# A change to a kernel

A Trainium2 kernel in Tile for eight cores. Each change is traced through the code before it is run; then its result is given, and at the end why.

## The inputs

From the reference program:

~~~python
D_MODEL = 1024
BATCH = 1
SEQ = 1024
DEPTH = 2
HEAD_DIM = 64
D_MIX = D_MODEL
N_Q_HEADS = 8
N_KV_HEADS = 2
GQA_GROUP = N_Q_HEADS // N_KV_HEADS
ATTN_W = N_Q_HEADS * HEAD_DIM
KV_W = N_KV_HEADS * HEAD_DIM
N_SG_HEADS = 4
SG_W = N_SG_HEADS * HEAD_DIM
SG_CHUNK = 128
N_CONV_GROUPS = 4
CONV_W = N_CONV_GROUPS * HEAD_DIM
CONV_K = 3
D_FF = 2816
Q_BLOCK = 128
GRID_W = 64
ROPE_THETA = 10000.0
AXIS_DIM = HEAD_DIM // 2
EPS = 1e-6
PROJ_SPLITS = (ATTN_W, KV_W, KV_W, SG_W, SG_W, CONV_W, CONV_W, CONV_W)
PROJ_W = sum(PROJ_SPLITS)
kernel_name = "hybrid_parallel_heads_encoder"
_drawn_inputs = setup_float32
def setup_float32(seed: int = 0) -> dict:
    key = jax.random.key(0)
    ks = jax.random.split(key, 16)
    f32 = jnp.float32
    nrm = lambda k, shape, s: jax.random.normal(k, shape, f32) * s
    res_scale = (2.0 * DEPTH) ** -0.5
    return {
        "x": jax.random.normal(ks[0], (BATCH, SEQ, D_MODEL), f32),
        "norm1_g": 1.0 + nrm(ks[1], (DEPTH, D_MODEL), 0.02),
        "w_in": nrm(ks[2], (DEPTH, D_MODEL, PROJ_W), D_MODEL ** -0.5),
        "q_norm_g": 1.0 + nrm(ks[3], (DEPTH, HEAD_DIM), 0.02),
        "k_norm_g": 1.0 + nrm(ks[4], (DEPTH, HEAD_DIM), 0.02),
        "sg_norm_g": 1.0 + nrm(ks[5], (DEPTH, SG_W), 0.02),
        "sg_w": nrm(ks[6], (DEPTH, N_SG_HEADS, SG_CHUNK, SG_CHUNK), 0.5 * SG_CHUNK ** -0.5),
        "sg_b": 1.0 + nrm(ks[7], (DEPTH, N_SG_HEADS, SG_CHUNK), 0.1),
        "conv_w": nrm(ks[8], (DEPTH, CONV_K, CONV_W), CONV_K ** -0.5),
        "w_out": nrm(ks[9], (DEPTH, D_MIX, D_MODEL), D_MIX ** -0.5 * res_scale),
        "norm2_g": 1.0 + nrm(ks[10], (DEPTH, D_MODEL), 0.02),
        "ffn_w_up": nrm(ks[11], (DEPTH, D_MODEL, 2 * D_FF), D_MODEL ** -0.5),
        "ffn_conv_w": nrm(ks[12], (DEPTH, CONV_K, 2 * D_FF), CONV_K ** -0.5),
        "ffn_w_down": nrm(ks[13], (DEPTH, D_FF, D_MODEL), D_FF ** -0.5 * res_scale),
    }
def setup_float32(seed=0):
    import zlib
    import numpy as np
    out = dict(_drawn_inputs(seed))
    spreads = {}
    factors = {'norm1_g': 3.778,
     'q_norm_g': 32.478,
     'k_norm_g': 34.12,
     'sg_norm_g': 40.319,
     'norm2_g': 18.286,
     'sg_b': 4.008}
    for name, (base, spread) in spreads.items():
        noise = np.random.default_rng([zlib.crc32(name.encode()), seed]).standard_normal(out[name].shape)
        drawn = base * np.exp(spread * noise) if base else spread * noise
        out[name] = __import__('jax').numpy.asarray(drawn.astype(out[name].dtype))
    for name, factor in factors.items():
        out[name] = (out[name] * factor).astype(out[name].dtype)
    return out
def setup_inputs():
    return {k: jnp.asarray(v).astype(jnp.bfloat16) for k, v in setup_float32(0).items()}
~~~

## The kernel

This version passes the check below.

~~~python
import numpy as np
from concourse import mybir, bass
from concourse.libnrt import get_dma_mask_from_physical, logical_to_physical_core_id, PhysicalAddress
from concourse.masks import make_identity
BF = mybir.dt.bfloat16
F32 = mybir.dt.float32
ACT = mybir.ActivationFunctionType
ALU = mybir.AluOpType
AX = mybir.AxisListType
GROUPS = [list(range(8))]
EPS = 1e-6
P = 128
T = 128
NF = 11
PE, DVE, ACTE, SP, PL = mybir.EngineType.PE, mybir.EngineType.DVE, mybir.EngineType.Activation, mybir.EngineType.SP, mybir.EngineType.Pool
EXPSET, SILUSET = "natural_log_exp_and_others", "silu_and_others"
def input_shard_spec():
    return {
        "x": (None, ("core_a", "core_b", "hbm"), None),
        "ffn_w_down": (None, "hbm", None),
    }
def _rope_tables():
    seq = np.arange(1024)
    row = (seq // 64).astype(np.float32)
    col = (seq % 64).astype(np.float32)
    inv = (1.0 / (np.float32(10000.0) ** (np.arange(16, dtype=np.float32) * np.float32(2.0) / np.float32(32)))).astype(np.float32)
    ar = (row[:, None] * inv[None, :]).astype(np.float32)
    ac = (col[:, None] * inv[None, :]).astype(np.float32)
    cr, sr, c_c, s_c = np.cos(ar), np.sin(ar), np.cos(ac), np.sin(ac)
    C = np.concatenate([cr, cr, c_c, c_c], axis=1)
    S = np.concatenate([-sr, sr, -s_c, s_c], axis=1)
    return np.concatenate([C, S], axis=1).astype(np.float32)
def _partner(arm):
    rank = arm.logical % 8
    ph = logical_to_physical_core_id(arm.logical - rank + (rank ^ 1), arm.node_id_4, trn_type="TRN2")
    return rank, PhysicalAddress.from_phys(ph, arm.node_id_4), get_dma_mask_from_physical(arm.pa.phys, ph)
def kernel(tc, ins, outs):
    nc = tc.nc
    out = outs[0][0]
    tab = nc.inline_tensor(_rope_tables(), name="rope_tab")
    cst = tc.alloc_tile_pool(name="cst", bufs=1)
    wp = tc.alloc_tile_pool(name="wp", bufs=1)
    sb = tc.alloc_tile_pool(name="sb", bufs=1)
    ps = tc.alloc_tile_pool(name="ps", bufs=1, space=bass.MemoryType.PSUM)
    with tc.manual_schedule(engines={PE, DVE, ACTE, SP, PL}):
        _body(tc, nc, ins, out, tab, cst, wp, sb, ps)
    for p_ in (ps, sb, wp, cst):
        p_.release()
def _body(tc, nc, ins, out, tab, cst, wp, sb, ps):
    V, A, G, S, TE = nc.vector, nc.scalar, nc.gpsimd, nc.sync, nc.tensor
    SYNC = mybir.DependencyInfo(mybir.DependencyClass.Sync, mybir.DependencyReason.DATA)
    def big(name):
        return ps.tile([P, 1024], F32, name=name, tag="big", bufs=2)
    def small(name, dt=F32):
        return ps.tile([P, 512], dt, name=name, tag="sm", bufs=3)
    def upslot(j):
        return small("pus") if j < 3 else pob("pup") if j == 3 else big("pub")
    def pob(name):
        return ps.tile([P, 512], F32, name=name, tag="po", bufs=1)
    loads = []
    def load(dst, src, gate=None):
        i = S.dma_start(out=dst, in_=src)
        if len(loads) >= 3:
            tc.add_manual_dep(i.ins, loads[-3].ins.name, SYNC, reason="load window")
        if gate is not None:
            tc.add_manual_dep(i.ins, gate.ins.name, SYNC, reason="load gate")
        loads.append(i)
    def w_in(l, c0, c1, k0=0, k1=8):
        return ins["w_in"][l].rearrange("(k p) n -> p k n", p=P)[:, k0:k1, c0:c1]
    WCOL = {"kv": (512, 768), "cv": (1280, 2048), "q": (0, 512), "sg": (768, 1280)}
    def load_in(l, nm, parts, gate=None):
        c0, c1 = WCOL[nm]
        t = wp.tile([P, 8, c1 - c0], BF, name="w" + nm)
        st = 8 // parts
        for j in range(parts):
            load(t[:, j * st:(j + 1) * st, :], w_in(l, c0, c1, j * st, (j + 1) * st), gate)
        return t
    def load_o(l, gate=None):
        t = wp.tile([P, 8, 1024], BF, name="wo")
        for a in (4, 6, 0, 2):
            load(t[:, a:a + 2, :], ins["w_out"][l].rearrange("(k p) n -> p k n", p=P)[:, a:a + 2, :], gate)
        return t
    groups = [(0, 3), (3, 6), (6, 9), (9, 11)]
    half = None
    def load_u(l, gi, gate=None, gate1=None):
        a, b = groups[gi]
        t = wp.tile([P, 8, 2, (b - a) * 128], BF, name=f"wu{gi}")
        for s in range(2):
            load(t[:, :, s, :],
                 ins["ffn_w_up"][l].rearrange("(k p) n -> p k n", p=P)[:, :, bass.ds(half * 1408 + (2816 * s + a * 128), (b - a) * 128)],
                 gate if s == 0 else (gate1 or gate))
        return t
    def load_d(l, gate=None):
        t = wp.tile([P, NF, 1024], BF, name="wd")
        for a, b in ((0, 3), (3, 6), (6, 9), (9, 11)):
            load(t[:, a:b, :], ins["ffn_w_down"][l].rearrange("(k p) n -> p k n", p=P)[:, a:b, :], gate)
        return t
    A.preload_act_table_set(EXPSET)
    junk = cst.tile([P, 512], BF, name="junk")
    V.memset(junk[:], 0.0)
    xin = sb.tile([P, 1024], BF, name="xin")
    S.dma_start(out=xin[:], in_=ins["x"][0])
    gn = {}
    def load_g(j):
        nm = ("norm1_g", "norm2_g")[j % 2]
        gn[j] = sb.tile([P, 1024], BF, name=f"gn{j % 2}")
        S.dma_start(out=gn[j][:], in_=ins[nm][j // 2:j // 2 + 1, :].to_broadcast([P, 1024]))
    load_g(0)
    W = {"kv": load_in(0, "kv", 1)}
    gqk = cst.tile([P, 2, 2, 64], BF, name="gqk")
    for j, nm in enumerate(("k_norm_g", "q_norm_g")):
        S.dma_start(out=gqk[:, j], in_=ins[nm][:, :].unsqueeze(0).to_broadcast([P, 2, 64]))
    rt = cst.tile([P, 128], F32, name="rt")
    A.dma_start(out=rt[:], in_=tab[bass.ds(A.partition_id() * 128, 128), :])
    W["q"] = load_in(0, "q", 2)
    W["sg"] = load_in(0, "sg", 2)
    sgg = cst.tile([P, 2, 256], BF, name="sgg")
    S.dma_start(out=sgg[:], in_=ins["sg_norm_g"][:, :].unsqueeze(0).to_broadcast([P, 2, 256]))
    rows = cst.tile([P, P], BF, name="rows")
    sgw = sb.tile([P, 8, P], BF, name="sgw", tag="pT", bufs=3)
    sgb = cst.tile([1, 1024], BF, name="sgb")
    one = cst.tile([1, 64], BF, name="one")
    V.memset(one[:], 1.0)
    frow = sb.tile([44, 6, P], BF, name="frow", tag="t1", bufs=2)
    def load_consts(gate):
        i = S.dma_start(out=rows[0:12, :], in_=ins["conv_w"].rearrange("l t (c f) -> (l t c) f", f=128))
        tc.add_manual_dep(i.ins, gate.ins.name, SYNC, reason="load gate")
        S.dma_start(out=sgb[:], in_=ins["sg_b"].rearrange("l h f -> (l h f)").unsqueeze(0))
        S.dma_start(out=sgw[:], in_=ins["sg_w"].rearrange("l h p q -> p (l h) q"))
    half = S.partition_id() % 2
    ident = cst.tile([P, P], BF, name="ident")
    make_identity(nc, ident[:])
    epsc = cst.tile([P, 1], F32, name="epsc")
    G.memset(epsc[:], EPS)
    KA = sb.tile([P, 8, 2, 128], BF, name="KA")
    qTas = [sb.tile([P, 8, 128], BF, name=f"qTa{j}") for j in range(2)]
    VB = sb.tile([P, 8, 130], BF, name="VB")
    HBs = [sb.tile([P, 10, 2, 8], BF, name=f"HB{j}") for j in range(2)]
    V.memset(KA[64:128, :, :, :], 0.0)
    V.memset(qTas[0][64:128, :, :], 0.0)
    kT = sb.tile([66, 2, 128], BF, name="kT")
    V.memset(kT[64:66, :, :], 1.0)
    for HB in HBs:
        G.memset(HB[:, 0], 0.0)
        G.memset(HB[:, 9], 0.0)
    vs = sb.tile([P, 130], BF, name="vs")
    G.memset(vs[:], 1.0)
    def tables(l):
        r = {}
        for j, nh, f in ((0, 2, 0.125), (1, 8, 1.0)):
            g = sb.tile([P, 64], F32, name=f"g{j}", bufs=1)
            G.tensor_scalar_mul(g[:], gqk[:, j, l, :], f)
            C = sb.tile([P, nh, 64], F32, name=f"CT{j}", bufs=1)
            Sn = sb.tile([P, nh, 64], F32, name=f"ST{j}", bufs=1)
            G.tensor_tensor(C[:], g[:].unsqueeze(1).to_broadcast([P, nh, 64]), rt[:, 0:64].unsqueeze(1).to_broadcast([P, nh, 64]), ALU.mult)
            g4 = g[:].rearrange("p (a b f) -> p a b f", a=2, b=2)
            r4 = rt[:, 64:128].rearrange("p (a b f) -> p a b f", a=2, b=2)
            s5 = Sn[:].rearrange("p h (a b f) -> p h a b f", a=2, b=2)
            for b in range(2):
                G.tensor_tensor(s5[:, 0, :, b, :], g4[:, :, 1 - b, :], r4[:, :, b, :], ALU.mult)
            n = 1
            while n < nh:
                G.tensor_copy(Sn[:, n:2 * n, :], Sn[:, 0:n, :])
                n *= 2
            r[j] = (C, Sn)
        return r
    RT = tables(0)
    cols = cst.tile([P, 12], F32, name="cols")
    fcol = cst.tile([P, 12, NF], F32, name="fcol")
    sgT = cst.tile([P, 8, P], BF, name="sgT")
    def const_a():
        pt = small("ptc", BF)
        TE.transpose(pt[:, 0:12], rows[0:12, :], ident[0:12, 0:12])
        V.tensor_copy(cols[:], pt[:, 0:12])
    def const_w():
        for l in range(2):
            pt = small("ptw", BF)
            for h in range(4):
                TE.transpose(pt[:, h * 128:(h + 1) * 128], sgw[:, l * 4 + h, :], ident[:])
            A.copy(sgT[:, l * 4:l * 4 + 4, :].rearrange("p h q -> p (h q)"), pt[:])
    def const_b():
        pt = small("ptf", BF)
        for j in range(6):
            TE.transpose(pt[:, j * 44:(j + 1) * 44], frow[:, j, :], ident[0:44, 0:44])
        V.tensor_copy(fcol[:], pt[:, 0:264].rearrange("p (a b c) -> p a b c", a=12, b=2)[:, :, bass.ds(pid % 2, 1), :].rearrange("p a o c -> p a (o c)"))
    def warm(n):
        t = small("warm")
        for _ in range(n):
            TE.matmul(t[:], junk[:, 0:128], junk[:], start=True, stop=True)
    def rsq(ss, n, d, name):
        r = sb.tile([P, n], F32, name=name, bufs=2)
        A.activation(r[:], ss, ACT.Ln, scale=1.0 / d, bias=epsc[:])
        A.activation(r[:], r[:], ACT.Exp, scale=-0.5)
        return r
    def norm_T(src, gi, dst, pre=None, nwarm=0):
        ss = sb.tile([P, 2], F32, name="ssn", bufs=2)
        hn = sb.tile([P, 1024], BF, name="hn")
        for hf in range(2):
            c = slice(hf * 512, hf * 512 + 512)
            if pre is not None:
                pre(hf)
            A.activation(hn[:, c], src[hf], ACT.Square, accum_out=ss[:, hf:hf + 1])
        st = sb.tile([P, 1], F32, name="sst", bufs=2)
        V.tensor_tensor(st[:], ss[:, 0:1], ss[:, 1:2], ALU.add)
        rs = rsq(st[:], 1, 1024, "rsn")
        if nwarm:
            warm(nwarm)
        for hf in range(2):
            c = slice(hf * 512, hf * 512 + 512)
            V.scalar_tensor_tensor(hn[:, c], src[hf], rs[:], gn[gi][:, c], ALU.mult, ALU.mult)
            pt = small("ptn", BF)
            for k in range(4):
                kk = hf * 4 + k
                TE.transpose(pt[:, k * 128:(k + 1) * 128], hn[:, kk * 128:(kk + 1) * 128], ident[:])
            (A.copy if hf == 0 else V.tensor_copy)(dst[:, hf * 4:hf * 4 + 4, :], pt[:].rearrange("p (k t) -> p k t", k=4))
    def rope_a(src, nh, tb, h0, eng=None):
        eng = eng or V
        C, Sn = tb
        t1 = sb.tile([P, 4, 64], F32, name="t1", tag="t1", bufs=2)
        t2 = sb.tile([P, 4, 64], F32, name="t2", bufs=2)
        V.tensor_tensor(t1[:, 0:nh, :], src, C[:, h0:h0 + nh, :], ALU.mult)
        v5 = lambda ap: ap.rearrange("p h (a b f) -> p (h a) b f", a=2, b=2)
        for b in range(2):
            V.tensor_tensor(v5(t2[:, 0:nh, :])[:, :, b, :], v5(src)[:, :, 1 - b, :], v5(Sn[:, h0:h0 + nh, :])[:, :, b, :], ALU.mult)
        eng.tensor_tensor(t1[:, 0:nh, :], t1[:, 0:nh, :], t2[:, 0:nh, :], ALU.add)
        return t1
    def rope_b(t1, nh, rs, dst, eng=None):
        (eng or V).tensor_tensor(dst, t1[:, 0:nh, :], rs.unsqueeze(2).to_broadcast([P, nh, 64]), ALU.mult)
    def share_edges(src):
        hb = sb.tile([P, 2, 8], BF, name="hb", bufs=2)
        V.tensor_copy(hb[:], src.rearrange("p k w -> p w k"))
        return hb
    def edges(HB, p0):
        return HB[:].rearrange("p r w k -> p (r w) k")[:, bass.ds(p0 * 2 + 1, 2, 3), :]
    Wf = {}
    xres, xparts = xin, [xin]
    pid = None
    warm(13)
    for l in range(2):
        hTe = sb.tile([P, 8, 130], BF, name="hTe")
        with tc.collective(replica_groups=GROUPS, shared_outs=[HBs[0][:], KA[0:66], VB[:]], sems=2, alternate_barrier_sems=True) as cc:
            norm_T([xres[:, 0:512], xres[:, 512:1024]], 2 * l, hTe[:, :, 1:129], nwarm=10 * l)
            hb = share_edges(hTe[:, :, 1:129:127])
            inc = cc.remote_dma_broadcast_einops(HBs[0][:, 1:9], hb[:], remote_sem=cc.sems[0], repeat="R p w k -> S p R w k")
            cc.wait_inc(cc.sems[0], inc, acquire=[HBs[0][:]])
            pk = small("pk")
            for k in range(8):
                TE.matmul(pk[:, 0:256], hTe[:, k, 1:129], W["kv"][:, k, :], start=(k == 0), stop=(k == 7))
            pq = small("pq")
            for k in range(8):
                TE.matmul(pq[:], hTe[:, k, 1:129], W["q"][:, k, :], start=(k == 0), stop=(k == 7))
            pk3 = pk[:, 0:128].rearrange("p (h d) -> p h d", h=2)
            sq = sb.tile([P, 512], F32, name="sq")
            A.activation(sq[:, 0:128], pk[:, 0:128], ACT.Square)
            ssk = sb.tile([P, 2], F32, name="ssk")
            V.tensor_reduce(ssk[:], sq[:, 0:128].rearrange("p (h d) -> p h d", h=2), AX.X, ALU.add)
            rk = rsq(ssk[:], 2, 64, "rk")
            t1 = rope_a(pk3, 2, RT[0], 0)
            A.copy(vs[:].rearrange("p (g f) -> p g f", g=2)[:, :, 0:64], pk[:, 128:256].rearrange("p (g f) -> p g f", g=2))
            kn = sb.tile([P, 2, 64], BF, name="kn")
            rope_b(t1, 2, rk[:], kn[:])
            ptk = small("ptk", BF)
            for g in range(2):
                TE.transpose(ptk[0:64, g * 128:(g + 1) * 128], kn[:, g, :], ident[:])
            V.tensor_copy(kT[0:64].rearrange("p g t -> p (g t)"), ptk[0:64, 0:256])
            if l == 1:
                V.tensor_copy(hTe[:, :, 0:130:129].rearrange("p k w -> p w k"), edges(HBs[0], pid))
            inc = cc.remote_dma_broadcast_einops(KA[0:66, :, :, :], kT[:], remote_sem=cc.sems[1], repeat="R p g t -> S p R g t")
            inc += cc.remote_dma_broadcast_einops(VB[:], vs[:], remote_sem=cc.sems[1], repeat="R p f -> S p R f")
            cc.wait_inc(cc.sems[1], inc, acquire=[KA[0:66], VB[:]])
        if l == 0:
            V.memset(qTas[1][64:128, :, :], 0.0)
            pid = V.partition_id()
            pxr = (pid // 2) * 2 + (pid + 1) % 2
        if l == 1:
            xh = sb.tile([P, 1024], BF, name="xh", tag="D")
            xl = sb.tile([P, 1024], BF, name="xl", tag="RB")
            A.copy(xh[:], xres[:])
            G.tensor_tensor(xl[:], xres[:], xh[:], ALU.subtract)
            xparts = [xh, xl]
        qTa = qTas[l]
        qa = sb.tile([P, 8, 64], BF, name="qa")
        pq3 = pq[:].rearrange("p (h d) -> p h d", h=8)
        sq = sb.tile([P, 512], F32, name="sq")
        A.activation(sq[:], pq[:], ACT.Square)
        ssq8 = sb.tile([P, 8], F32, name="ssq8")
        V.tensor_reduce(ssq8[:], sq[:].rearrange("p (h d) -> p h d", h=8), AX.X, ALU.add)
        rq = rsq(ssq8[:], 8, 64, "rq")
        tq = [rope_a(pq3[:, 0:4, :], 4, RT[1], 0)]
        rope_b(tq[0], 4, rq[:, 0:4], qa[:, 0:4, :])
        tq.append(rope_a(pq3[:, 4:8, :], 4, RT[1], 4, G))
        rope_b(tq[1], 4, rq[:, 4:8], qa[:, 4:8, :], G)
        Hs = sb.tile([P, 2, 8, 130], BF, name="Hs")
        blk2 = tc.collective(replica_groups=GROUPS, shared_outs=[Hs[:, 0], HBs[1][:]], sems=1, alternate_barrier_sems=True)
        cc2 = blk2.__enter__()
        G.memset(Hs[:, 1, :, 0:130:129], 0.0)
        mixT = sb.tile([P, 8, 128], BF, name="mixT")
        st_ = {}
        def sg1():
            pg = small("pg")
            for k in range(8):
                TE.matmul(pg[:], hTe[:, k, 1:129], W["sg"][:, k, :], start=(k == 0), stop=(k == 7))
            jk = sb.tile([P, 256], F32, name="jk", tag="sq")
            ssv = sb.tile([P, 1], F32, name="ssv")
            A.activation(jk[:], pg[:, 256:512], ACT.Square, accum_out=ssv[:])
            rv = rsq(ssv[:], 1, 256, "rv")
            su = sb.tile([P, 256], F32, name="su")
            A.copy(su[:], pg[:, 0:256])
            vn = sb.tile([P, 256], BF, name="vn")
            V.scalar_tensor_tensor(vn[:], pg[:, 256:512], rv[:], sgg[:, l, :], ALU.mult, ALU.mult)
            st_["su"], st_["vn"] = su, vn
        def sg2():
            pm = small("pm")
            for h in range(4):
                TE.matmul(pm[:, h * 64:(h + 1) * 64], sgT[:, l * 4 + h, :], st_["vn"][:, h * 64:(h + 1) * 64], start=True, stop=False)
                TE.matmul(pm[:, h * 64:(h + 1) * 64], sgb[:, (l * 4 + h) * 128:(l * 4 + h + 1) * 128], one[:], start=False, stop=True)
            go = sb.tile([P, 256], BF, name="go")
            V.tensor_tensor(go[:], pm[:, 0:256], st_["su"][:], ALU.mult)
            st_["go"] = go
        def sg3():
            ptg = small("ptg", BF)
            for c in range(2):
                TE.transpose(ptg[:, c * 128:(c + 1) * 128], st_["go"][:, c * 128:(c + 1) * 128], ident[:])
            A.copy(mixT[:, 4:6, :].rearrange("p c t -> p (c t)"), ptg[:, 0:256])
        def halo():
            V.tensor_copy(hTe[:, :, 0:130:129].rearrange("p k w -> p w k"), edges(HBs[0], pid))
        def cv(c):
            pc = small("pc")
            for j, (f, lo, hi) in enumerate(((2 + c, 0, 130), (4 + c, 0, 130), (c, 1, 129))):
                for k in range(8):
                    TE.matmul(pc[:, j * 130:j * 130 + hi - lo], W["cv"][:, k, f * 128:(f + 1) * 128], hTe[:, k, lo:hi], start=(k == 0), stop=(k == 7))
            cs = sb.tile([P, 388], F32, name="cs", bufs=2)
            A.copy(cs[:], pc[:, 0:388])
            z = sb.tile([P, 130], F32, name="z", bufs=2)
            G.tensor_tensor(z[:], cs[:, 0:130], cs[:, 130:260], ALU.mult)
            wc = [cols[:, l * 6 + t3 * 2 + c:1 + l * 6 + t3 * 2 + c] for t3 in range(3)]
            ca = sb.tile([P, 128], F32, name="ca", bufs=2)
            G.tensor_scalar_mul(ca[:], z[:, 1:129], wc[1])
            st_[f"cv{c}"] = (cs, z, ca, wc)
        def cvb(c):
            cs, z, ca, wc = st_[f"cv{c}"]
            V.scalar_tensor_tensor(ca[:], z[:, 0:128], wc[0], ca[:], ALU.mult, ALU.add)
            V.scalar_tensor_tensor(ca[:], z[:, 2:130], wc[2], ca[:], ALU.mult, ALU.add)
            G.tensor_tensor(mixT[:, 6 + c, :], ca[:], cs[:, 260:388], ALU.mult)
        def qt(g):
            ptq = small("ptq", BF)
            for h in range(4):
                TE.transpose(ptq[0:64, h * 128:(h + 1) * 128], qa[:, g * 4 + h, :], ident[:])
            A.copy(qTa[0:64, g * 4:g * 4 + 4, :].rearrange("p h t -> p (h t)"), ptq[0:64, :])
        if l == 0:
            sg1()
        else:
            cv(0)
            cv(1)
        qt(0)
        if l == 0:
            warm(2)
        hl, pTs, po_, gate1 = {}, {}, {}, []
        def att_a(h):
            g = h // 4
            s1 = big("s1")
            for hf in range(2):
                i = TE.matmul(s1[:, hf * 512:(hf + 1) * 512], qTa[:, h, :], KA[:, hf * 4:hf * 4 + 4, g, :], start=True, stop=True)
                gate1.append(i)
            nm = sb.tile([P, 1], F32, name="nm", bufs=3)
            V.tensor_reduce(nm[:], s1[:], AX.X, ALU.max, negate=True)
            hl[h] = sb.tile([P, 2], BF, name="hl", bufs=3)
            G.tensor_copy(hl[h][:, 0:1], nm[:])
            G.tensor_tensor(hl[h][:, 1:2], nm[:], hl[h][:, 0:1], ALU.subtract)
        def att_b(h):
            pta = small("pta", BF)
            TE.transpose(pta[0:2, 0:128], hl[h][:], ident[:])
            A.copy(qTa[64:66, h, :], pta[0:2, 0:128])
        def att_c(h):
            g = h // 4
            pTs[h] = sb.tile([P, 8, 128], BF, name="pT", bufs=3)
            for hf in range(2):
                s2 = small("s2")
                for r in range(4):
                    TE.matmul(s2[:, r * 128:(r + 1) * 128], KA[:, hf * 4 + r, g, :], qTa[:, h, :], start=True, stop=True)
                A.activation(pTs[h][:, hf * 4:hf * 4 + 4, :].rearrange("p r t -> p (r t)"), s2[:], ACT.Exp)
        def att_d(h):
            g, h4 = h // 4, h % 4
            if h4 == 0:
                po_[g] = pob("po")
            for r in range(8):
                TE.matmul(po_[g][:, h4 * 65:(h4 + 1) * 65], pTs[h][:, r, :], VB[:, r, g * 65:(g + 1) * 65], start=(r == 0), stop=(r == 7))
        aos = {}
        def fin_a(g):
            po4 = po_[g][:, 0:260].rearrange("p (h f) -> p h f", h=4)
            rec = sb.tile([P, 4], F32, name="rec", bufs=2)
            V.reciprocal(rec[:], po4[:, :, 64])
            aos[g] = sb.tile([P, 256], BF, name="ao", bufs=2)
            V.tensor_tensor(aos[g][:].rearrange("p (h f) -> p h f", h=4), po4[:, :, 0:64], rec[:].unsqueeze(2).to_broadcast([P, 4, 64]), ALU.mult)
        def fin_b(g):
            pto = small("pto", BF)
            for c in range(2):
                TE.transpose(pto[:, c * 128:(c + 1) * 128], aos[g][:, c * 128:(c + 1) * 128], ident[:])
            A.copy(mixT[:, g * 2:g * 2 + 2, :].rearrange("p c t -> p (c t)"), pto[:, 0:256])
        def late(f, *a):
            return lambda: f(*a)
        if l == 0:
            fill = {1: [late(qt, 1)], 3: [halo, const_a], 6: [const_w], 7: [sg2], 8: [sg3], 9: [late(cv, 0)], 10: [late(cv, 1)], 11: [late(cvb, 0), late(cvb, 1)]}
        else:
            fill = {1: [late(qt, 1)], 2: [late(cvb, 0)], 3: [late(cvb, 1)], 7: [sg1], 9: [sg2], 10: [sg3]}
        for s in range(12):
            if s < 8:
                att_a(s)
            if 0 <= s - 3 < 8:
                att_c(s - 3)
            if 0 <= s - 2 < 8:
                att_b(s - 2)
            if s > 8:
                for f in fill.get(s, ()):
                    f()
            if 0 <= s - 4 < 8:
                att_d(s - 4)
            if s == 7:
                fin_a(0)
            if s == 8:
                fin_b(0)
            if s == 0 and l == 0:
                load_consts(gate1[0])
                W["cv"] = load_in(0, "cv", 2, gate1[0])
                W["o"] = load_o(0)
                load_g(1)
                S.dma_start(out=frow[:], in_=ins["ffn_conv_w"].rearrange("l t (c f) -> c (l t) f", f=128))
            if s == 0 and l == 1:
                W["o"] = load_o(1, gate1[0])
                Wf["u0"] = load_u(1, 0)
            if s <= 8:
                for f in fill.get(s, ()):
                    f()
        fin_a(1)
        px = [big("px0")[:, 0:512], big("px1")[:, 0:512]]
        order = [4, 5, 0, 1, 6, 7, 2, 3] if l == 0 else [6, 7, 0, 1, 4, 5, 2, 3]
        def oproj(ks):
            for hf in range(2):
                for k in ks:
                    TE.matmul(px[hf], mixT[:, k, :], W["o"][:, k, hf * 512:(hf + 1) * 512], start=False, stop=(k == 3))
        for hf in range(2):
            for i, r in enumerate(xparts):
                TE.matmul(px[hf], ident[:], r[:, hf * 512:(hf + 1) * 512], start=(i == 0), stop=False)
        oproj(order[0:4])
        fin_b(1)
        oproj(order[4:6])
        oproj(order[6:8])
        x1 = sb.tile([P, 1024], F32, name="x1")
        if l == 0:
            Wf["u0"] = load_u(0, 0)
        norm_T(px, 2 * l + 1, Hs[:, 1, :, 1:129], nwarm=8)
        if l == 0:
            const_b()
        hb = share_edges(Hs[:, 1, :, 1:129:127])
        for hf in range(2):
            A.copy(x1[:, hf * 512:(hf + 1) * 512], px[hf])
        A.preload_act_table_set(SILUSET)
        pus = []
        def up_own(slot):
            f, s = slot // 2, slot % 2
            pu = upslot(slot)[:, 0:260]
            for k in range(8):
                TE.matmul(pu[:, 131:259], Wf["u0"][:, k, s, f * 128:(f + 1) * 128], Hs[:, 1, k, 1:129], start=(k == 0), stop=(k == 7))
            pus.append(pu)
        for arm in tc.SwitchCoreId([mybir.EngineType.Pool], n=256):
            rank, pa, m = _partner(arm)
            cc2.remote_dma(Hs[:, 0], Hs[:, 1], remote_sem=cc2.sems[0], pid=pa.pnc, routing_id=pa.rid, dma_engine_mask=m)
        inc = cc2.remote_dma_broadcast_einops(HBs[1][:, 1:9], hb[:], remote_sem=cc2.sems[0], repeat="R p w k -> S p R w k")
        cc2.wait_inc(cc2.sems[0], inc + 16, acquire=[Hs[:, 0], HBs[1][:]])
        blk2.__exit__(None, None, None)
        for j in range(6):
            up_own(j)
        for seg, p0 in ((1, pid), (0, pxr)):
            i = V.tensor_copy(Hs[:, seg, :, 0:130:129].rearrange("p k w -> p w k"), edges(HBs[1], p0))
        gate2 = i
        if l == 0:
            Wf["u1"] = load_u(0, 1, None, gate2)
            Wf["u2"] = load_u(0, 2, gate2)
            Wf["u3"] = load_u(0, 3)
            Wf["d"] = load_d(0)
            load_g(2)
            load_g(3)
            Wn = {"kv": load_in(1, "kv", 1), "q": load_in(1, "q", 2), "sg": load_in(1, "sg", 2)}
        else:
            Wf["u1"] = load_u(1, 1, gate2)
            Wf["u2"] = load_u(1, 2, gate2)
            Wf["u3"] = load_u(1, 3)
            Wf["d"] = load_d(1)
        acts = []
        slot = 0
        for gi, (a, b) in enumerate(groups):
            for f in range(a, b):
                res = []
                for s in range(2):
                    lhs = [Wf[f"u{gi}"][:, k, s, (f - a) * 128:(f - a + 1) * 128] for k in range(8)]
                    if slot < 6:
                        pu = pus[slot]
                        for k in range(8):
                            TE.matmul(pu[:, 0:130], lhs[k], Hs[:, 0, k, :], start=(k == 0), stop=(k == 7))
                        for k in range(8):
                            TE.matmul(pu[:, 130:260:129], lhs[k], Hs[:, 1, k, 0:130:129], start=(k == 0), stop=(k == 7))
                    else:
                        j = slot % 6
                        pu = upslot(j)[:, 0:260]
                        for k in range(8):
                            TE.matmul(pu, lhs[k], Hs[:, :, k, :], start=(k == 0), stop=(k == 7))
                    slot += 1
                    wc = [fcol[:, l * 6 + t3 * 2 + s, f:f + 1] for t3 in range(3)]
                    u3 = pu.rearrange("p (s t) -> p s t", s=2)
                    t = sb.tile([P, 2, 128], F32, name=f"cu{s}", bufs=2)
                    A.mul(t[:], u3[:, :, 1:129], wc[1])
                    if s == 0:
                        V.scalar_tensor_tensor(t[:], u3[:, :, 0:128], wc[0], t[:], ALU.mult, ALU.add)
                    else:
                        t0 = sb.tile([P, 2, 128], F32, name="cu2", bufs=2)
                        A.mul(t0[:], u3[:, :, 0:128], wc[0])
                    V.scalar_tensor_tensor(t[:], u3[:, :, 2:130], wc[2], t[:], ALU.mult, ALU.add)
                    if s == 1:
                        G.tensor_tensor(t[:], t[:], t0[:], ALU.add)
                    res.append(t)
                sl = sb.tile([P, 2, 128], F32, name="sl", bufs=2)
                A.activation(sl[:], res[0][:], ACT.Silu)
                at = sb.tile([P, 2, 128], BF, name=f"at{f}")
                G.tensor_tensor(at[:], sl[:], res[1][:], ALU.mult)
                acts.append(at)
        A.preload_act_table_set(EXPSET)
        if l == 0:
            RT = tables(1)
        D = sb.tile([P, 1024], BF, name="D")
        RB = sb.tile([P, 1024], BF, name="RB")
        def down(hf, th, name):
            pd = small(name)
            for f in range(NF):
                TE.matmul(pd[:], acts[f][:, th, :], Wf["d"][:, f, hf * 512:(hf + 1) * 512], start=(f == 0), stop=(f == NF - 1))
            return pd
        def down2(q, name):
            pd = small(name)
            for f in range(NF):
                TE.matmul(pd[:, 0:256], acts[f][:, 1, :], Wf["d"][:, f, q * 256:(q + 1) * 256], start=(f == 0), stop=(f == NF - 1))
            return pd
        def exchange(c):
            with tc.collective(replica_groups=GROUPS, shared_outs=[RB[:, c]], sems=1, alternate_barrier_sems=True) as cc:
                for arm in tc.SwitchCoreId([mybir.EngineType.Pool], n=256):
                    rank, pa, m = _partner(arm)
                    cc.remote_dma(RB[:, c], D[:, c], remote_sem=cc.sems[0], pid=pa.pnc, routing_id=pa.rid, dma_engine_mask=m)
                cc.wait_inc(cc.sems[0], 16, acquire=[RB[:, c]])
        C2 = [slice(0, 512), slice(512, 1024)]
        if l == 0:
            for hf in range(2):
                pd = down(hf, 0, "pd")
                A.copy(D[:, C2[hf]], pd[:])
            exchange(slice(0, 1024))
            x2 = sb.tile([P, 1024], F32, name="x2")
            pds = [down(0, 1, "pdo")] + [down2(q, "pdq") for q in (2, 3)]
            for hf in range(2):
                gate3 = V.tensor_tensor(x1[:, C2[hf]], x1[:, C2[hf]], RB[:, C2[hf]], ALU.add)
            V.tensor_tensor(x2[:, C2[0]], pds[0][:], x1[:, C2[0]], ALU.add)
            for q in (2, 3):
                c = slice(q * 256, q * 256 + 256)
                V.tensor_tensor(x2[:, c], pds[q - 1][:, 0:256], x1[:, c], ALU.add)
            xres = x2
            Wn["cv"] = load_in(1, "cv", 2, gate3)
            W = Wn
        else:
            OUT = [wp.tile([P, 8, 512], BF, name="wsg"), wp.tile([P, 8, 512], BF, name="wq")]
            xo = sb.tile([P, 1024], BF, name="xo", tag="xin")
            def finish(hf):
                c = C2[hf]
                pdo = down(hf, 1, "pdo")
                V.tensor_tensor(x1[:, c], x1[:, c], RB[:, c], ALU.add)
                V.tensor_tensor(xo[:, c], pdo[:], x1[:, c], ALU.add)
            def bcast(cc, hf):
                c = C2[hf]
                inc = cc.remote_dma_broadcast_einops(OUT[hf][:], xo[:, c], remote_sem=cc.sems[0], repeat="R p f -> S p R f")
                return inc, OUT[hf][:]
            pd = down(0, 0, "pd")
            A.copy(D[:, C2[0]], pd[:])
            exchange(C2[0])
            finish(0)
            pd = down(1, 0, "pd")
            A.copy(D[:, C2[1]], pd[:])
            with tc.collective(replica_groups=GROUPS, shared_outs=[OUT[0][:], RB[:, C2[1]]], sems=2, alternate_barrier_sems=True) as cc:
                inc, ap = bcast(cc, 0)
                for arm in tc.SwitchCoreId([mybir.EngineType.Pool], n=256):
                    rank, pa, m = _partner(arm)
                    cc.remote_dma(RB[:, C2[1]], D[:, C2[1]], remote_sem=cc.sems[1], pid=pa.pnc, routing_id=pa.rid, dma_engine_mask=m)
                cc.wait_inc(cc.sems[0], inc, acquire=[ap])
                cc.wait_inc(cc.sems[1], 16, acquire=[RB[:, C2[1]]])
            finish(1)
            with tc.collective(replica_groups=GROUPS, shared_outs=[OUT[1][:]], sems=1, alternate_barrier_sems=True) as cc:
                inc, ap = bcast(cc, 1)
                cc.wait_inc(cc.sems[0], inc, acquire=[ap])
            for hf in range(2):
                c = C2[hf]
                S.dma_start(out=out.rearrange("(r p) f -> p r f", p=P)[:, :, c], in_=OUT[hf][:])
~~~

## The check

Each version is built for the chip and then run in the instruction-level simulator with its race detector on. The run must end, and the outputs must be finite and agree with the reference within bounds. A version can fail by a data race, a semaphore race, a deadlock, NaN or inf, wrong values, a read of memory that it has not written, or a refusal by the build. The simulator fills memory that was never written with NaN and refuses most reads of bytes that still belong to an earlier tile. Tile gives a tile its slot at its first write; tiles of one tag take their slots in the order in which the code first writes them, while other ready work may be reordered; a deadlock over slots is found when the kernel is built.

## Change 1, to the kernel above

~~~diff
--- before.py
+++ after.py
@@ -34,6 +34,14 @@
     rank = arm.logical % 8
     ph = logical_to_physical_core_id(arm.logical - rank + (rank ^ 1), arm.node_id_4, trn_type="TRN2")
     return rank, PhysicalAddress.from_phys(ph, arm.node_id_4), get_dma_mask_from_physical(arm.pa.phys, ph)
+def _rank0(arm):
+    rank = arm.logical % 8
+    ph = logical_to_physical_core_id(arm.logical - rank, arm.node_id_4, trn_type="TRN2")
+    return rank, PhysicalAddress.from_phys(ph, arm.node_id_4), get_dma_mask_from_physical(arm.pa.phys, ph)
+def _arrivals(arm):
+    base = arm.logical - arm.logical % 8
+    phs = [logical_to_physical_core_id(base + r, arm.node_id_4, trn_type="TRN2") for r in range(8)]
+    return sum(bin(get_dma_mask_from_physical(p, phs[0])).count("1") for p in phs)
 def kernel(tc, ins, outs):
     nc = tc.nc
     out = outs[0][0]
@@ -329,6 +337,9 @@
             for j, (f, lo, hi) in enumerate(((2 + c, 0, 130), (4 + c, 0, 130), (c, 1, 129))):
                 for k in range(8):
                     TE.matmul(pc[:, j * 130:j * 130 + hi - lo], W["cv"][:, k, f * 128:(f + 1) * 128], hTe[:, k, lo:hi], start=(k == 0), stop=(k == 7))
+            st_[f"pc{c}"] = pc
+        def cvp(c):
+            pc = st_[f"pc{c}"]
             cs = sb.tile([P, 388], F32, name="cs", bufs=2)
             A.copy(cs[:], pc[:, 0:388])
             z = sb.tile([P, 130], F32, name="z", bufs=2)
@@ -351,8 +362,11 @@
             sg1()
         else:
             cv(0)
+            cvp(0)
             cv(1)
         qt(0)
+        if l == 1:
+            cvp(1)
         if l == 0:
             warm(2)
         hl, pTs, po_, gate1 = {}, {}, {}, []
@@ -399,17 +413,30 @@
             A.copy(mixT[:, g * 2:g * 2 + 2, :].rearrange("p c t -> p (c t)"), pto[:, 0:256])
         def late(f, *a):
             return lambda: f(*a)
-        if l == 0:
-            fill = {1: [late(qt, 1)], 3: [halo, const_a], 6: [const_w], 7: [sg2], 8: [sg3], 9: [late(cv, 0)], 10: [late(cv, 1)], 11: [late(cvb, 0), late(cvb, 1)]}
+        px = [None, None]
+        def resid():
+            for hf in range(2):
+                px[hf] = big(f"px{hf}")[:, 0:512]
+                for i, r in enumerate(xparts):
+                    TE.matmul(px[hf], ident[:], r[:, hf * 512:(hf + 1) * 512], start=(i == 0), stop=False)
+        def oproj(ks):
+            for hf in range(2):
+                for k in ks:
+                    TE.matmul(px[hf], mixT[:, k, :], W["o"][:, k, hf * 512:(hf + 1) * 512], start=False, stop=(k == 3))
+        if l == 0:
+            fill = {1: [late(qt, 1)], 3: [halo, const_a], 5: [const_w], 7: [sg2], 8: [sg3], 9: [late(cv, 0), late(cvp, 0)],
+                    10: [late(cv, 1), late(cvp, 1), late(cvb, 0), late(cvb, 1)], 11: [resid]}
+            order = [4, 5, 0, 1, 6, 7, 2, 3]
         else:
-            fill = {1: [late(qt, 1)], 2: [late(cvb, 0)], 3: [late(cvb, 1)], 7: [sg1], 9: [sg2], 10: [sg3]}
+            fill = {1: [late(qt, 1)], 2: [late(cvb, 0)], 3: [late(cvb, 1)], 5: [sg1], 7: [sg2], 8: [sg3], 9: [resid], 10: [late(oproj, [6, 7])], 11: [late(oproj, [4, 5])]}
+            order = [0, 1, 2, 3]
         for s in range(12):
             if s < 8:
                 att_a(s)
+            if 0 <= s - 2 < 8:
+                att_b(s - 2)
             if 0 <= s - 3 < 8:
                 att_c(s - 3)
-            if 0 <= s - 2 < 8:
-                att_b(s - 2)
             if s > 8:
                 for f in fill.get(s, ()):
                     f()
@@ -432,19 +459,13 @@
                 for f in fill.get(s, ()):
                     f()
         fin_a(1)
-        px = [big("px0")[:, 0:512], big("px1")[:, 0:512]]
-        order = [4, 5, 0, 1, 6, 7, 2, 3] if l == 0 else [6, 7, 0, 1, 4, 5, 2, 3]
-        def oproj(ks):
-            for hf in range(2):
-                for k in ks:
-                    TE.matmul(px[hf], mixT[:, k, :], W["o"][:, k, hf * 512:(hf + 1) * 512], start=False, stop=(k == 3))
-        for hf in range(2):
-            for i, r in enumerate(xparts):
-                TE.matmul(px[hf], ident[:], r[:, hf * 512:(hf + 1) * 512], start=(i == 0), stop=False)
-        oproj(order[0:4])
+        oproj(order[0:2])
+        if l == 0:
+            oproj(order[2:4])
         fin_b(1)
-        oproj(order[4:6])
-        oproj(order[6:8])
+        if l == 0:
+            oproj(order[4:6])
+        oproj([2, 3])
         x1 = sb.tile([P, 1024], F32, name="x1")
         if l == 0:
             Wf["u0"] = load_u(0, 0)
@@ -462,10 +483,10 @@
             for k in range(8):
                 TE.matmul(pu[:, 131:259], Wf["u0"][:, k, s, f * 128:(f + 1) * 128], Hs[:, 1, k, 1:129], start=(k == 0), stop=(k == 7))
             pus.append(pu)
+        inc = cc2.remote_dma_broadcast_einops(HBs[1][:, 1:9], hb[:], remote_sem=cc2.sems[0], repeat="R p w k -> S p R w k")
         for arm in tc.SwitchCoreId([mybir.EngineType.Pool], n=256):
             rank, pa, m = _partner(arm)
             cc2.remote_dma(Hs[:, 0], Hs[:, 1], remote_sem=cc2.sems[0], pid=pa.pnc, routing_id=pa.rid, dma_engine_mask=m)
-        inc = cc2.remote_dma_broadcast_einops(HBs[1][:, 1:9], hb[:], remote_sem=cc2.sems[0], repeat="R p w k -> S p R w k")
         cc2.wait_inc(cc2.sems[0], inc + 16, acquire=[Hs[:, 0], HBs[1][:]])
         blk2.__exit__(None, None, None)
         for j in range(6):
@@ -562,34 +583,40 @@
             Wn["cv"] = load_in(1, "cv", 2, gate3)
             W = Wn
         else:
-            OUT = [wp.tile([P, 8, 512], BF, name="wsg"), wp.tile([P, 8, 512], BF, name="wq")]
             xo = sb.tile([P, 1024], BF, name="xo", tag="xin")
-            def finish(hf):
-                c = C2[hf]
-                pdo = down(hf, 1, "pdo")
-                V.tensor_tensor(x1[:, c], x1[:, c], RB[:, c], ALU.add)
-                V.tensor_tensor(xo[:, c], pdo[:], x1[:, c], ALU.add)
-            def bcast(cc, hf):
-                c = C2[hf]
-                inc = cc.remote_dma_broadcast_einops(OUT[hf][:], xo[:, c], remote_sem=cc.sems[0], repeat="R p f -> S p R f")
-                return inc, OUT[hf][:]
-            pd = down(0, 0, "pd")
-            A.copy(D[:, C2[0]], pd[:])
-            exchange(C2[0])
-            finish(0)
-            pd = down(1, 0, "pd")
-            A.copy(D[:, C2[1]], pd[:])
-            with tc.collective(replica_groups=GROUPS, shared_outs=[OUT[0][:], RB[:, C2[1]]], sems=2, alternate_barrier_sems=True) as cc:
-                inc, ap = bcast(cc, 0)
-                for arm in tc.SwitchCoreId([mybir.EngineType.Pool], n=256):
-                    rank, pa, m = _partner(arm)
-                    cc.remote_dma(RB[:, C2[1]], D[:, C2[1]], remote_sem=cc.sems[1], pid=pa.pnc, routing_id=pa.rid, dma_engine_mask=m)
-                cc.wait_inc(cc.sems[0], inc, acquire=[ap])
-                cc.wait_inc(cc.sems[1], 16, acquire=[RB[:, C2[1]]])
-            finish(1)
-            with tc.collective(replica_groups=GROUPS, shared_outs=[OUT[1][:]], sems=1, alternate_barrier_sems=True) as cc:
-                inc, ap = bcast(cc, 1)
-                cc.wait_inc(cc.sems[0], inc, acquire=[ap])
-            for hf in range(2):
-                c = C2[hf]
-                S.dma_start(out=out.rearrange("(r p) f -> p r f", p=P)[:, :, c], in_=OUT[hf][:])
+            cuts = [(0, 512, "wsg"), (512, 768, "wkv"), (768, 1024, "wq")]
+            OUT = [wp.tile([P, 8, b - a], BF, name=nm) for a, b, nm in cuts]
+            with tc.collective(replica_groups=GROUPS, shared_outs=[RB[:]] + [o[:] for o in OUT], sems=5, alternate_barrier_sems=True) as cc:
+                def swap(c, sem):
+                    for arm in tc.SwitchCoreId([mybir.EngineType.Pool], n=256):
+                        rank, pa, m = _partner(arm)
+                        cc.remote_dma(RB[:, c], D[:, c], remote_sem=cc.sems[sem], pid=pa.pnc, routing_id=pa.rid, dma_engine_mask=m)
+                    cc.wait_inc(cc.sems[sem], 16, acquire=[RB[:, c]])
+                def gather(j):
+                    a, b, _ = cuts[j]
+                    for arm in tc.SwitchCoreId([mybir.EngineType.Pool], n=256):
+                        rank, pa, m = _rank0(arm)
+                        cc.remote_dma(OUT[j][:, rank, :], xo[:, a:b], remote_sem=cc.sems[2 + j], pid=pa.pnc, routing_id=pa.rid, dma_engine_mask=m)
+                        if rank == 0:
+                            cc.wait_inc(cc.sems[2 + j], _arrivals(arm), acquire=[OUT[j][:]])
+                def part(th, a, b):
+                    pd = small("pd")
+                    for f in range(NF):
+                        TE.matmul(pd[:, 0:b - a], acts[f][:, th, :], Wf["d"][:, f, a:b], start=(f == 0), stop=(f == NF - 1))
+                    if th == 0:
+                        A.copy(D[:, a:b], pd[:, 0:b - a])
+                    else:
+                        V.tensor_tensor(x1[:, a:b], x1[:, a:b], RB[:, a:b], ALU.add)
+                        V.tensor_tensor(xo[:, a:b], pd[:, 0:b - a], x1[:, a:b], ALU.add)
+                part(0, 0, 512)
+                swap(C2[0], 0)
+                part(1, 0, 512)
+                gather(0)
+                part(0, 512, 1024)
+                swap(C2[1], 1)
+                part(1, 512, 768)
+                gather(1)
+                part(1, 768, 1024)
+                gather(2)
+            for (a, b, _), o in zip(cuts, OUT):
+                S.dma_start(out=out.rearrange("(r p) f -> p r f", p=P)[:, :, a:b], in_=o[:])
~~~

### Trace

1. The diff, hunk by hunk.
   - New helpers `_rank0` (address of rank 0 and route mask) and `_arrivals` (sum of mask bit counts over eight sources).
   - `cv(c)` is split into matmuls into `pc` (tag `sm`) and `cvp(c)`. In layer 1 `cvp(1)` moves after `qt(0)`.
   - `px`, `resid` and `oproj` move ahead of the loop. `resid` takes tag `big` at s=11 (l=0) or s=9 (l=1). `const_w` moves to s=5; layer 1's sg steps go to 5, 7, 8; layer 0's cv steps are regrouped; `att_b` precedes `att_c`.
   - The calls after `fin_a(1)` are shortened.
   - The `HBs[1]` broadcast is issued before the pair transfer of `Hs`, on the same semaphore.
   - The layer 1 tail: one collective with five semaphores, `OUT` of widths 512/256/256 on tags `wsg`, `wkv`, `wq`, a gather to rank 0 in place of two broadcasts, and three output DMAs.

2. The `sm` slots (three) for the split convolution in layer 1. First writes run `pk`, `pq`, `ptk`, `pc0`, `pc1`, `ptq`. Can `ptq` be stuck behind `pc1`, whose reader `A.copy(cs[:], pc[:, 0:388])` now comes later on ScalarE? `pk` and `ptk` are read before this point and `pc0` is emptied by `cvp(0)`. `pq` is read by Square and the rope steps, which precede. While `pc1` is held, two other slots can serve `ptq`. `qt(0)`'s copy needs only `qa`, so `cvp(1)` follows it. `pc` is 388 fp32 columns, 1552 bytes, inside one bank, and its three groups run one after another. Closed.

3. `cs`, `z` and `ca` have two buffers each, and the values for c=0 and c=1 occupy both until `cvb`. In layer 1 `cvb(0)` is at s=2 and `cvb(1)` at s=3, after both `cvp` calls. In layer 0, s=10 runs cv(1), cvp(1), cvb(0), cvb(1). Every entry of `st_` exists before its read.

4. `const_w` at s=5 reads `sgw`, which holds one of three `pT` slots from its DMA, traced at s=0. pT0 comes at s=3 and pT1 at s=4. At s=5 `att_c(2)` writes pT2 before `const_w` in program order. Does pT2 wait for `sgw`? `att_d(0)` ran at s=4, so pT0's slot is free then. Slots come from a free pool, so pT2 takes it. `sgT` is first read by `sg2` at s=7. Closed.

5. `att_b(s-2)` before `att_c(s-3)`: at s=3 this is `att_b(1)`, then `att_c(0)`. `att_c(0)` needs rows 64:66 of head 0, written by `att_b(0)` at s=2. At s=9 it is `att_b(7)` and `att_c(6)`; at s=10 `att_c(7)`. `att_a(h)` reads the zeros two trips before `att_b(h)` overwrites them. The order holds.

6. The `big` slots: `s1` for head 7 is the last, at s=7. `px0` and `px1` follow at s=9 or 11, each waiting for a reduce already traced. Each uses only the first bank of its own two-bank tile, so the two open groups share no bank. `resid` starts each group once.
   Layer 0's k order is 4,5 then 0,1 then 6,7 then 2,3. Layer 1's is 6,7 (s=10), 4,5 (s=11), 0,1, then 2,3. All eight appear once and k=3 is last with `stop`.
   The operands: `sg3` at s=8 writes chunks 4,5; `cvb` at s=2 and 3 in layer 1, and at s=10 in layer 0, writes 6,7; `fin_b(0)` at s=8 writes 0,1; `fin_b(1)` writes 2,3. `xh` and `xl` precede. Closed.

7. Moved layer 1 sg steps: `pg` is written at s=5 and emptied by `A.copy(su[:]...)` and the vector step for `vn`. `sg2` at s=7 reads both and `sg3` at s=8 reads `go`. `jk` takes tag `sq` after the q square was reduced. No read outruns its write.

8. The broadcast and pair transfer add to the same semaphore, and one wait takes `inc + 16` before either destination is used. Swapping the issue order changes neither sum nor the sources `hb` and `Hs[:, 1]`. A partial count is never waited on. Closed.

9. The tail's swaps: `part(0, 0, 512)` writes `D[:, 0:512]`, `swap` sends it and waits 16 on sem 0, then `part(1, 0, 512)` reads `RB[:, 0:512]`. The second half uses sem 1; `part(1, 512, 768)` and `part(1, 768, 1024)` read the acquired columns 512:1024. Columns of `x1`, `xo` and `pd` agree: 512, 256, 256. Each `pd` is within a bank. The `OUT` tags need 8192, 4096 and 4096 bytes per partition against earlier tiles of 8192, 4096 and 8192, so they do not grow.

10. Can the Pool queue deadlock? Rank 0 sits in the gather wait before issuing `swap(C2[1], 1)`. Its count needs gather(0) from ranks 0 to 7. Rank 1 needs rank 0's first swap, already sent; ranks 2 to 7 pair among themselves. All reach gather(0) without rank 0's second swap. No cycle.

11. The gather count: `_arrivals` assumes that a transfer raises the semaphore once per bit of its mask. The pair wait of 16 agrees if that mask has sixteen bits; the mask function and the remote increment are left out. The Trainium skill's DMA page says that a completion counts the participating engines, with HWDGE writing the remainder up to 16, so the printed lines do not settle this count for narrower masks. It stays unresolved.

12. Who writes `OUT` on each core? The only writers are `cc.remote_dma(OUT[j][:, rank, :], xo[:, a:b], ... pid=pa.pnc ...)`, and `pa` comes from `_rank0`. All eight slices therefore land on rank 0. The removed code broadcast `xo` to every core through `repeat="R p f -> S p R f"` and waited on every core.
    The wait is now under `if rank == 0:`, so ranks 1 to 7 neither receive nor acquire.

13. Who reads `OUT`? `S.dma_start(out=out.rearrange(...)[:, :, a:b], in_=o[:])` stands outside the switch and runs on every core. On rank 3, for example, `OUT[0]` sits in the slot of `W["sg"]`, `OUT[1]` in that of `W["kv"]` and `OUT[2]` in that of `W["q"]`. The last bytes written there are layer 1 weights. Naming `OUT` in `shared_outs` reserves the tile; no printed line puts data in it on that core. The read covers all 128 partitions of an unwritten tile over an earlier tile's bytes. Could a rank test guard it? None surrounds the final loop. The simulator refuses such a read.

14. If that read were tolerated, `out` on ranks 1 to 7 would be finite weight data. That matters only if those cores' outputs are compared, which the printed lines leave open. On rank 0, given the right count, the output is complete: slot r holds rows r*128 to r*128+127.

15. Weighing: attention, projection and pair transfers close. The unresolved count of step 11 is possible trouble. The read of step 13 is certain on seven cores on every schedule, and it comes at the output DMA. The forecast is a refused read of bytes left by the earlier weight tiles. A pass remains possible if only rank 0 is judged and ownership is settled by the collective itself.

Verdict before the run: it reads memory that it has not written, or goes out of bounds (chance of passing: 36 in 100).

### Result

The version read memory that it had not written, or went out of bounds.

~~~text
concourse.bass_interp.WorkerFailure: Worker process crashed during simulation: 2 (exit code 1), 3 (exit code 1), 4 (exit code 1)
Worker 2 raised RuntimeError: Attempt to read data for sbuf tensor wsg_3175 (id: 319) accessed memory that's potentially conflicting with
- wsg_1129 (line 81, id: 119)
(The other workers' errors are in this exception's `raised`, and on stderr.)
~~~

## Trying a fix

Step 13 found this fault: worker 2 reads wsg_3175 (id 319), which is OUT[0], over wsg_1129 (id 119), a weight tile. Pushing `xo` to all cores replaces the rank 0 sends and their unsettled counts, and leaves every core's output complete.

~~~diff
--- before.py
+++ after.py
@@ -35,12 +35,4 @@
     ph = logical_to_physical_core_id(arm.logical - rank + (rank ^ 1), arm.node_id_4, trn_type="TRN2")
     return rank, PhysicalAddress.from_phys(ph, arm.node_id_4), get_dma_mask_from_physical(arm.pa.phys, ph)
-def _rank0(arm):
-    rank = arm.logical % 8
-    ph = logical_to_physical_core_id(arm.logical - rank, arm.node_id_4, trn_type="TRN2")
-    return rank, PhysicalAddress.from_phys(ph, arm.node_id_4), get_dma_mask_from_physical(arm.pa.phys, ph)
-def _arrivals(arm):
-    base = arm.logical - arm.logical % 8
-    phs = [logical_to_physical_core_id(base + r, arm.node_id_4, trn_type="TRN2") for r in range(8)]
-    return sum(bin(get_dma_mask_from_physical(p, phs[0])).count("1") for p in phs)
 def kernel(tc, ins, outs):
     nc = tc.nc
@@ -595,9 +587,6 @@
                 def gather(j):
                     a, b, _ = cuts[j]
-                    for arm in tc.SwitchCoreId([mybir.EngineType.Pool], n=256):
-                        rank, pa, m = _rank0(arm)
-                        cc.remote_dma(OUT[j][:, rank, :], xo[:, a:b], remote_sem=cc.sems[2 + j], pid=pa.pnc, routing_id=pa.rid, dma_engine_mask=m)
-                        if rank == 0:
-                            cc.wait_inc(cc.sems[2 + j], _arrivals(arm), acquire=[OUT[j][:]])
+                    inc = cc.remote_dma_broadcast_einops(OUT[j][:], xo[:, a:b], remote_sem=cc.sems[2 + j], repeat="R p f -> S p R f")
+                    cc.wait_inc(cc.sems[2 + j], inc, acquire=[OUT[j][:]])
                 def part(th, a, b):
                     pd = small("pd")
~~~

All eight slices of each OUT tile now arrive on every core, and the output DMA waits for the count that the broadcast itself returns. Each cut keeps its own semaphore, and no tile grows. The new risk is three broadcasts interleaved with two pair transfers in one collective, or an ordering fault that the refused read hid. The earlier version used the same broadcast form, so a pass is likelier than not. Chance of passing: 76 in 100.

The patched version passed the check.

The run confirms the patched version as a whole, in the simulator and not on a chip. The patch cures the fault, because every core's `OUT` is now filled before it is read. It gives up the gather to rank 0, so eight cores again receive `xo`. A version that keeps the gather and runs that DMA on rank 0 alone was not tried.

## Why change 1 failed

The rule comes from the check text: most reads of bytes that still belong to an earlier tile are refused, and the printed message shows that this one is. Naming a tile in `shared_outs` writes nothing into it. Before the change, `remote_dma_broadcast_einops(OUT[hf][:], ...)` filled `OUT` on every core that later read it.

On a chip the unrepaired version would store stale weights on ranks 1 to 7, while rank 0's result stays intact given the right count (not run).

The trace in hindsight. Steps 12 and 13 decided it: rank 0 is the only destination, and the output DMA is unguarded.

Step 10 is false in "Rank 0 sits in the gather wait before issuing": here `wait_inc` on the collective's `cc.sems`, without `block_collective=True`, executes nothing and holds no engine. No deadlock follows anyway. Step 9's "waits 16 on sem 0" is wrong in the same way: `swap` itself does not wait. The later accesses to the acquired `RB[:, c]` do, and they still come after the count.

Step 12 is false in "neither receive nor acquire". Those ranks receive nothing, but the join pads their arms to the largest total, so later reads of `OUT` wait there too. The padding brings no data.

Step 11 rested on left-out mask code. The patched version keeps the pair count of 16 and drops `_arrivals`, so its pass does not settle the gather's count. It also leaves step 14 open, since every core's output is now complete.

To carry over. When a broadcast to every core becomes a gather to one rank, check each later read of the receive buffer that still runs on every core, and who writes those bytes on the cores that receive nothing.
